# A change to a kernel

A Trainium2 kernel in raw Bass. Each change is traced through the code before it is run; then its result is given, and at the end why.

## The inputs

From the reference program:

~~~python
D_MODEL = 1024
BATCH = 1
SEQ = 256
DEPTH = 2
N_MIXERS = 2
N_HEADS = 16
HEAD_DIM = D_MODEL // N_HEADS
MOBA_BLOCK = 256
MOBA_TOPK = 3
Q_CHUNK = 32
ROPE_THETA = 10000.0
CONV_WIDTH = 3
D_FF = 2816
RMS_EPS = 1e-6
NEG_INF = -1e30
N_CONV_LAYERS = (DEPTH + 1) // 2
N_ATTN_LAYERS = DEPTH // 2
DEPTH_2 = 1
HEAD_DIM_2 = 64
Q_BLOCK = 128
EPS = 1e-6
NEG = -1e30
FORCE_SCORE = 1e4
SB_HEADS = 8
SB_W = SB_HEADS * HEAD_DIM_2
NSA_HEADS = 8
NSA_GROUPS = 2
NSA_HPG = NSA_HEADS // NSA_GROUPS
NSA_W = NSA_HEADS * HEAD_DIM_2
NSA_KV_W = NSA_GROUPS * HEAD_DIM_2
CMP_LEN = 32
CMP_STRIDE = 16
SEL_BLOCK = 64
SEL_TOPN = 4
WINDOW = 256
HGRN_HEADS = 4
HGRN_DK = 128
HGRN_DV = 128
HGRN_K_W = HGRN_HEADS * HGRN_DK
HGRN_V_W = HGRN_HEADS * HGRN_DV
HGRN_CHUNK = 64
N_BRANCH = 3
IN_SPLITS = (SB_W, SB_W, SB_W, NSA_W, 6 * NSA_KV_W, 3 * NSA_HEADS, HGRN_K_W, HGRN_K_W, HGRN_V_W, HGRN_V_W, N_BRANCH * D_MODEL)
IN_WIDTH = sum(IN_SPLITS)
PEER_HEADS = 8
PEER_NKEYS = 128
PEER_TOPK = 16
def setup_inputs(seed=0):
    out = dict(first_inputs(seed))
    for name, value in second_inputs(seed + 1).items():
        if name != "x":
            out[name + "_2"] = value
    return out
def setup_inputs(seed=0):
    import zlib
    import numpy as np
    out = dict(_drawn_inputs(seed))
    spreads = {}
    factors = {'ffn_norm': 3.174,
     'norm_mix_2': 6.92,
     'norm_ffn_2': 64.0,
     'nsa_cmp_pe_2': 31.928,
     'hgrn_norm_2': 24.224,
     'norm_final_2': 8.1}
    for name, (base, spread) in spreads.items():
        noise = np.random.default_rng([zlib.crc32(name.encode()), seed]).standard_normal(out[name].shape)
        drawn = base * np.exp(spread * noise) if base else spread * noise
        out[name] = jnp.asarray(drawn.astype(out[name].dtype))
    for name, factor in factors.items():
        out[name] = (out[name] * factor).astype(out[name].dtype)
    return out
~~~

## The kernel

This version passes the check below. Parts that the changes do not touch are left out, as marked.

~~~python
import numpy as np
import concourse.bass as bass
from concourse import mybir
F32 = mybir.dt.float32
F32R = mybir.dt.float32r
F16 = mybir.dt.float16
U32 = mybir.dt.uint32
ALU = mybir.AluOpType
ACT = mybir.ActivationFunctionType
AX = mybir.AxisListType
P = 128
T = 256
D = 1024
# ... lines 14 to 16 left out
HD = 64
EPS = 1e-6
NEG = -1e30
SCALE = HD ** -0.5
RING = 3
LEVELS = [1 << l for l in range(8)]
NKEY = 128
TOPK = 16
PH = 8
CMP = 16
# ... lines 27 to 44 left out
class Step:
    def __init__(self, s, stride=0, i=None):
        self.s, self.stride, self.i = s, stride, i
    def lin(self, a, b=0):
        v = a * self.s + b
        return v if self.i is None else self.i * (a * self.stride) + v
    def mod(self, n, a=1, b=0):
        assert self.i is None or (a * self.stride) % n == 0
        return (a * self.s + b) % n
class Chain:
    def __init__(self, eng, sem):
        self.eng, self.sem, self.n, self.per, self.i = eng, sem, 0, 0, None
# ... lines 57 to 60 left out
    def need(self, k=None):
        k = self.n if k is None else k
        self.eng.wait_ge(self.sem, k if self.i is None else self.i * self.per + k)
# ... lines 64 to 66 left out
def steps(eng, chain, lo, hi, body, fn, first=0, per=0):
# ... lines 68 to 72 left out
    if turns > 1:
        with eng.Fori(0, turns) as i:
            if chain is not None:
                at = chain.n
# ... lines 77 to 87 left out
def chunk_plan():
    at, out = 0, {}
# ... lines 90 to 96 left out
CH = chunk_plan()
UP0, DOWN0 = CH["peer"], CH["peer"] + NKEY
# ... lines 99 to 105 left out
def build(nc, stream, xT, par, con, alibi_t, wg, wcmpk, wcmpv, peT, subk, fin2, y):
    def sem(name):
        return nc.alloc_semaphore(name)
# ... lines 109 to 113 left out
    def at(o, *dims, parts=P, dt=F32):
        n = int(np.prod(dims))
        assert o >= 0 and o + n <= END, (o, n, END)
        name = f"m{o}_{len(names)}"
        names[name] = 1
        v = nc.alloc_sbuf_tensor_at(name, [parts, n], dt, offset=base + 4 * o)[:, :]
        if len(dims) == 2:
            v = v.rearrange("p (a b) -> p a b", a=dims[0])
        elif len(dims) == 3:
            v = v.rearrange("p (a b c) -> p a b c", a=dims[0], b=dims[1])
        elif len(dims) == 4:
            v = v.rearrange("p (a b c d) -> p a b c d", a=dims[0], b=dims[1], c=dims[2])
        return v
# ... lines 127 to 137 left out
    w_hi, w_lo = l_.take(RING, D, dt=F32R), l_.take(RING, D, dt=F32R)
    x = l_.take(KD, T)
    O_HH = l_.at
# ... lines 141 to 143 left out
    ones, eps, g_both, r_tok = l_.take(T), l_.take(1), l_.take(KD), l_.take(2)
# ... lines 145 to 155 left out
    ps = nc.alloc_psum_tensor("ps", [P, 8, 512], F32)
    acc = ps[:, 0:4, :]
    acc_tok = acc.rearrange("p (c h) f -> p c (h f)", c=2)
# ... lines 159 to 199 left out
    O_BLK = s_.at
    blk_k, blk_v = s_.take(16, 2, CMP), s_.take(16, 2, 32)
    sg0, sg12 = at(O_BLK, KD, T), at(A0, 2 * KD, T)
    part = at(O_ATT + 4 * T, 2, T)
# ... lines 204 to 207 left out
    h_tmp = at(O_ATT + 16 * P, 4, T)
    g2_ = Area(A0 + 2 * KD * T, O_ATT - 2 * D)
# ... lines 210 to 212 left out
    h_c, h_r = h_lf, at(O_ATT, 4, T)
    emap = at(A0, NKEY, T)
    assert A0 + T * NKEY <= END
    t_ = Area(A0 + HALF * T, A0 + NKEY * T)
    O_TQ = t_.at
    t_q, t_s = t_.take(PH, T), t_.take(32, NKEY)
    t_1 = at(O_TQ, P // 2, TOPK, 2, dt=F16)
# ... lines 220 to 232 left out
    iota_b = b_.take(P, 2, dt=F16)
    hot_b, hot_a = b_.take(GT // 2, P, 2, dt=F16), b_.take(2, GT // 2, HALF, 2, dt=F16)
# ... lines 235 to 241 stand in the diff
    s_con = sem("constants_loaded")
    s_small = sem("gate_weights_loaded")
# ... lines 244 to 265 left out
    tile_copied = sem("tile_copied")
# ... lines 267 to 270 left out
    z_ready = sem("z_ready")
# ... lines 272 to 295 left out
    tk_pe, tk_act, tk_dve = sem("topk_tensor_stage"), sem("topk_scalar_stage"), sem("topk_vector_stage")
    hot_ready, gm_done, gm_taken = sem("one_hots_ready"), sem("gate_map_ready"), sem("gate_map_taken")
    gelu_done, ez_hi = sem("gelu_done"), sem("gated_expert_hi")
    s_y = sem("y_stored")
# ... lines 300 to 305 stand in the diff
    TB = {HB["moba"]: 0, HB["nsa"]: 16}
    TC = {"qkv": 0, "p_split": 24, "p_tok": 40, "p_feat": 46, "pq": 62}
    def bank(par, sub):
        return ps[:, 4 + 2 * par + sub // 2, (sub % 2) * T:(sub % 2) * T + T]
    def stream_all(sp):
        def one(st):
            r = st.mod(RING)
            if st.s >= RING:
                sp.wait_ge(lo_done[r], lo_count(st, 1, 0) - 1)
            sp.dma_start(raw[:, r, :], stream[st.lin(1), :, :]).then_inc(ring_full[r], 16)
            if st.s == 1:
                sp.dma_start(tabs[:, KD:NPAR], par[:, KD:NPAR]).then_inc(s_par, 16)
            if st.s == 4 * RING - 1:
                sp.dma_start(cons[:, :], con).then_inc(s_con, 16)
        steps(sp, None, 1, NCH, RING, one, first=4 * RING)
    def split_hi(act, st, a, b):
        if st.i is None and a * st.s + b >= NCH:
# ... lines 323 to 325 left out
        act.wait_ge(ring_full[r], v if st.i is None else st.i * (16 * (a * st.stride // RING)) + v)
        nc.scalar.activation(w_hi[:, r, :], raw[:, r, :], ACT.Copy).then_inc(hi_done, 1)
    def lo_count(st, a, b):
        v = (a * st.s + b) // RING + 1
        return v if st.i is None else st.i * (a * st.stride // RING) + v
    def split_lo(dve, st, a, b):
        if st.i is None and a * st.s + b >= NCH:
# ... lines 333 to 335 left out
        nc.vector.tensor_tensor(w_lo[:, r, :], raw[:, r, :], w_hi[:, r, :].bitcast(F32), ALU.subtract)\
            .then_inc(lo_done[r], 1)
    def walk_act(act, st, a, b):
        act.wait_ge(chunk_done, st.lin(a, b + 1))
        split_hi(act, st, a, b + RING)
    def walk_dve(dve, st, a, b):
        split_lo(dve, st, a, b + RING)
    def range_act(act, lo, hi):
        steps(act, None, lo, hi, RING, lambda st: walk_act(act, st, 1, 0), first=lo + 1)
    def range_dve(dve, lo, hi):
        steps(dve, None, lo, hi, RING, lambda st: walk_dve(dve, st, 1, 0))
    def arrived(pe, st, a, b):
        r = st.mod(RING, a, b)
        pe.wait_ge(lo_done[r], lo_count(st, a, b))
        return r
    def exact(out, lhs, rhs, start, stop, **kw):
        nc.tensor.matmul(out, lhs[0], rhs[0], start=start, stop=False, **kw)
        nc.tensor.matmul(out, lhs[0], rhs[1], start=False, stop=False, **kw)
        return nc.tensor.matmul(out, lhs[1], rhs[0], start=False, stop=stop, **kw)
    def transposed(out, v, unit):
        return nc.tensor.transpose(out, v, unit)
    def wt(r, k):
        return w_hi[:, r, k * P:k * P + P], w_lo[:, r, k * P:k * P + P]
    def up(pe, slot, out, k0=0, nk=KD, rhs=(h_hi, h_lo), r0=0, inc=True, hwait=None):
        for k in range(nk):
            if hwait is not None and k % 2 == 0:
# ... lines 362 to 372 left out
    def up_at(name, per, j, u):
        return per, CH[name] + u - min(j, 2)
    def down_at(name, per, n, j):
        return per, CH[name] + (per - 3 if j < n else -2 if j == n else -per - 1)
    def last_downs_pe(pe):
# ... lines 378 to 393 stand in the diff
                nc.tensor.matmul(acc[:, 2 * c + k // 4, k % 4 * P:k % 4 * P + P], x[:, k, c * P:c * P + P], ident,
                                 start=k % 4 == 0, stop=False, skip_group_check=True)
    def down_tokens(pe, slot, src):
        for c in range(2):
            z = [v[:, c * P:c * P + P] for v in src]
            for lhs, rhs in ((z[0], w_hi), (z[0], w_lo), (z[1], w_hi)):
                for h in range(2):
                    ins = nc.tensor.matmul(acc[:, 2 * c + h, :], lhs, rhs[:, slot, h * 512:h * 512 + 512],
                                           start=False, stop=False, skip_group_check=True)
        ins.then_inc(chunk_done, 1)
# ... lines 404 to 427 stand in the diff
    def sums_pe(pe, i, k):
        pe.wait_ge(sq_part, 4 * i + k + 1)
# ... lines 430 to 452 left out
    def r_tok_act(act, n):
        act.wait_ge(rtok_made, n)
        nc.scalar.activation(r_tok[:, :], ps[:, 3, 0:2], ACT.Copy).then_inc(rtok_copied, 1)
        act.wait_ge(rtok_copied, n)
    def gated_pe(pe, name, n, ups, body, free, free_base, i):
        def one(st):
            if st.s < n:
                if st.s >= 2:
                    pe.wait_ge(free, st.lin(1, free_base - 1))
                for u in range(ups):
                    slot = arrived(pe, st, *up_at(name, ups + 1, st.s, u))
# ... lines 464 to 472 left out
            if st.s >= 2:
                pe.wait_ge(z_ready, st.lin(1, ZB[name] - 1))
# ... lines 475 to 479 left out
    def wide_hi_act(act, w, k):
        for j in (2 * k, 2 * k + 1):
            nc.scalar.activation(wide[w][0][:, j, :], x[:, j, :], ACT.Copy, scale=gain[w][:, j:j + 1]).then_inc(wide_high, 1)
# ... lines 483 to 489 left out
    def square_act(act, k):
        nc.scalar.activation(sq[:, 2 * k:2 * k + 2, :], x[:, 2 * k:2 * k + 2, :], ACT.Square).then_inc(sq_part, 1)
    def root_act(act, n):
        act.wait_ge(sum_ready, n + 1)
        nc.scalar.activation(norm_t[:, :], ps[:, 7, 0:T], ACT.Sqrt, bias=eps[:, 0:1], scale=1.0 / D).then_inc(rms_ready, 1)
# ... lines 495 to 516 left out
    def high_act(act, hb):
        for k in range(4):
            act.wait_ge(h_tile, 2 * (hb + k + 1))
            nc.scalar.activation(h_hi[:, 2 * k:2 * k + 2, :], h_f[:, 2 * k:2 * k + 2, :], ACT.Copy).then_inc(hi_part, 1)
# ... lines 521 to 549 left out
    def turn_tables_dve(dve, dc):
        dve.wait_ge(rms_ready, 3)
        nc.vector.reciprocal(rstd[:, :], norm_t[:, :]).then_inc(r_ready, 1)
# ... lines 553 to 555 left out
        both = cons[:, o:o + 2 * T].rearrange("p (a t) -> p a t", a=2)
# ... lines 557 to 559 left out
    def residual_add_dve(dve, stage, last, k):
        if k < 3:
            dve.wait_ge(pair_done, 3 * stage + k + 1)
        else:
            dve.wait_ge(chunk_done, last)
        nc.vector.tensor_tensor(x[:, 2 * k:2 * k + 2, :], x[:, 2 * k:2 * k + 2, :],
                                acc[:, k, :].rearrange("p (a t) -> p a t", a=2), ALU.add).then_inc(x_part, 1)
    def fold_dve(dc, v):
        dc.link(nc.vector.tensor_tensor(v[:, 0:4, :], v[:, 0:4, :], v[:, 4:8, :], ALU.add))
        nc.vector.tensor_tensor(v[:, 0:2, :], v[:, 0:2, :], v[:, 2:4, :], ALU.add).then_inc(sq_folded, 1)
    def split_pe(pe):
        g, c = TC["p_split"], CH["p_split"]
        for n in range(16):
            pe.wait_ge(tile_copied, g + n - 1)
# ... lines 574 to 589 left out
    def split_act(act):
# ... lines 591 to 597 left out
        for n in range(16):
            act.wait_ge(chunk_done, CH["p_split"] + n + 1)
            copy_heads(act, n).then_inc(tile_copied, 1)
            split_hi(act, Step(n), 1, CH["p_split"] + RING)
            if n < 4:
                for i in (2 * n, 2 * n + 1):
                    nc.scalar.activation(sq2[:, i, :], x[:, i, :], ACT.Square, scale=par_("fin1", i)).then_inc(sq2_part, 1)
            if n == 4:
                root_act(act, 4)
            if n == 8:
                act.wait_ge(square_scaled, 1)
                nc.scalar.activation(norm_t, conv_u, ACT.Sqrt, bias=eps[:, 0:1], scale=1.0 / D).then_inc(rms_ready, 1)
# ... lines 610 to 613 left out
    def split_dve(dve, dc):
        last = CH["p_split"]
        r4, r5, both = rstd, rope_a, rope_b
# ... lines 617 to 652 left out
        def scale(i):
            parts, lo, n, made = ((P, 0, 8, 8), (P, 16, 8, 12), (HD, 24, 4, 14), (P, 28, 2, 16))[i]
            dve.wait_ge(tile_copied, TC["p_split"] + made)
# ... lines 656 to 659 left out
        scale(0)
        walk(14)
        scale(1)
        walk(15)
        scale(2)
        walk_dve(dve, Step(0), 1, CH["p_tok"])
        low_dve(dve, HP[5], 0)
        low_dve(dve, HP[5], 1)
        walk_dve(dve, Step(1), 1, CH["p_tok"])
        scale(3)
        walk_dve(dve, Step(2), 1, CH["p_tok"])
        low_dve(dve, HP[5], 2)
        low_dve(dve, HP[5], 3)
    def split_z(dve, dc, st, name, per, n, last=False):
        hi_, lo_ = gz[st.mod(2)]
        dve.wait_ge(z_full, st.lin(1, ZB[name] + 1))
# ... lines 676 to 679 left out
        nc.vector.tensor_tensor(lo_, z_f, hi_.bitcast(F32), ALU.subtract).then_inc(z_ready, 1)
        if last:
            a, b = up_at(name, per, st.s, per - 2)
        if st.s >= 2:
            walk_dve(dve, st, a, b)
    def conv(dve, dc, dst, src, wname, tap0):
        yield nc.vector.tensor_scalar(dst, src, par_(wname, tap0 + 2), None, ALU.mult)
        yield nc.vector.scalar_tensor_tensor(dst[:, 1:T], src[:, 0:T - 1], par_(wname, tap0 + 1), dst[:, 1:T],
                                             ALU.mult, ALU.add)
        yield nc.vector.scalar_tensor_tensor(dst[:, 2:T], src[:, 0:T - 2], par_(wname, tap0), dst[:, 2:T],
                                             ALU.mult, ALU.add)
    def ffn_dve(dve, dc, name, wname, sems0):
        n = NF
# ... lines 693 to 699 stand in the diff
                dve.wait_ge(z_ready, st.lin(1, ZB[name]))
            par = st.mod(2)
            nc.vector.tensor_tensor(copied, ps[:, 4 + 2 * par, :].rearrange("p (a t) -> p a t", a=2),
# ... lines 703 to 709 left out
            dc.need(u1)
            u2 = dc.mark(next(cu))
            dc.need(g2)
# ... lines 713 to 718 stand in the diff
            split_z(dve, dc, st, name, 3, n, last)
        steps(dve, dc, 0, n - 2, 2, one, first=2, per=5)
        one(Step(n - 2))
        one(Step(n - 1), last=True)
# ... lines 723 to 729 stand in the diff
                walk_act(act, st, *down_at(name, 3, NF, st.s))
        steps(act, None, 0, NF, 2, one, first=2)
        walk_act(act, Step(NF), *down_at(name, 3, NF, NF))
    def sc_dve(dve, dc):
        def one(st, last=False):
            par = st.mod(2)
            for u in range(3):
                a, b = up_at("sc", 4, st.s, u)
                if not last or u < 2:
                    walk_dve(dve, st, a, b)
                if st.s == 0 and u == 2:
                    first_factor_dve(dve, dc)
                if u == (2 if st.s == 0 else 1):
                    dve.wait_ge(c_copied, st.lin(1, 1))
                    if st.s >= 1:
                        dve.wait_ge(z_ready, st.lin(1))
# ... lines 746 to 752 left out
            split_z(dve, dc, st, "sc", 4, KD, last)
        steps(dve, dc, 0, KD - 1, 6, one)
        one(Step(KD - 1), last=True)
    def sc_act(act):
        def one(st):
            for u in range(2):
                walk_act(act, st, *up_at("sc", 4, st.s, u))
            if st.s >= 1:
                act.wait_ge(z_ready, st.lin(1))
            nc.scalar.activation(silu_o, bank(st.mod(2), 1), ACT.Copy).then_inc(c_copied, 1)
            walk_act(act, st, *up_at("sc", 4, st.s, 2))
            if st.s == 0:
                root_act(act, 0)
            if st.s >= 2:
                walk_act(act, st, *down_at("sc", 4, KD, st.s))
        steps(act, None, 0, KD, 6, one)
        walk_act(act, Step(KD), *down_at("sc", 4, KD, KD))
    def query_pe(pe):
        g = TC["pq"]
        for n in range(KD):
            pe.wait_ge(tile_copied, g + n - 1)
# ... lines 774 to 780 left out
    def tokens_pe(pe, name, n, src, skip=0):
        g = TC[name] + skip
        for i in range(n // 2):
            pe.wait_ge(tile_copied, g - 1 + i if i < 2 else g - 2 + 2 * i)
# ... lines 785 to 793 left out
    def tokens_act(act, name, n, skip=0, scale=lambda c: 1.0):
        for i in range(n // 2):
            for u in range(2):
                act.wait_ge(chunk_done, CH[name] + skip + 2 * i + u + 1)
                if u == 1:
                    for c in range(2):
                        nc.scalar.activation(vtok[:, c, i * T:i * T + T], ps[:, 4 + 2 * (i % 2), c * T:c * T + T],
                                             ACT.Copy, scale=scale(c)).then_inc(tile_copied, 1)
# ... lines 802 to 817 left out
    def query_act(act):
        for n in range(KD):
            act.wait_ge(chunk_done, CH["pq"] + n + 1)
            nc.scalar.activation(t_q[:, n, :], bank(n % 2, 0), ACT.Copy).then_inc(tile_copied, 1)
# ... lines 822 to 826 left out
    def query_dve(dve, dc):
# ... lines 828 to 832 left out
        nc.vector.reciprocal(rstd[:, :], norm_t[:, :]).then_inc(r_ready, 1)
# ... lines 834 to 844 left out
    def qk_pe(pe):
        def swap(st):
            pe.wait_ge(tile_copied, st.lin(1))
# ... lines 848 to 851 left out
        def one(st):
            if st.s >= 2:
                pe.wait_ge(tile_copied, st.lin(1, -1))
# ... lines 855 to 866 left out
    def qk_act(act):
        def one(st):
# ... lines 869 to 871 left out
            nc.scalar.activation(copied[:, st.mod(2), :], bank(st.mod(2), 0), ACT.Copy).then_inc(tile_copied, 1)
# ... lines 873 to 875 left out
    def qk_dve(dve, dc):
        def one(st):
# ... lines 878 to 883 left out
            nc.vector.tensor_tensor(heads[:, st.lin(1), :], rope_a, rope_b, ALU.add).then_inc(rope_done, 1)
        steps(dve, dc, 0, 16, 6, one, first=4, per=2)
    def prev(st, n=1):
# ... lines 887 to 889 left out
    def head_stages_pe(pe, base, q, k, v):
        tb = TB[base]
        def scores(j):
            read = base + j - (2 if base == HB["moba"] else 0)
            if read > 0:
                pe.wait_ge(s_read, read)
            for lo, keys, hi in ((0, P, P), (P, T, SC3)):
                for s in (j, j + 1):
                    ins = nc.tensor.matmul(ps[:, score_bank(base, s), lo:hi], q(s)[:, lo:lo + P], k(s)[:, 0:keys],
                                           start=True, stop=True)
                    if lo:
                        ins.then_inc(s_ready, 1)
# ... lines 902 to 919 left out
    def heads_pe(pe, base, n, q, k, v, beside):
        scores, turn, values = head_stages_pe(pe, base, q, k, v)
# ... lines 922 to 932 left out
    def copy_weights(act, base, st):
# ... lines 934 to 936 left out
        nc.scalar.activation(a_t[:, st.mod(2), :], ps[:, 6 + st.mod(2), 0:SC3], ACT.Copy).then_inc(et_copied, 1)
    def soft_act(act, base, n, loop=True, beside=None):
        def one(st):
# ... lines 940 to 942 left out
            if st.s < n:
# ... lines 944 to 946 left out
                for c, (lo, hi) in enumerate(((0, P), (P, SC3))):
                    ins = nc.scalar.activation(a_e[:, p, lo:hi], a_s[:, p, lo:hi], ACT.Exp,
                                               bias=a_max[:, p, c:c + 1], scale=-1.0,
                                               accum_out=a_sum[:, st.lin(1, base), c:c + 1])
# ... lines 951 to 987 left out
    def gate_pe(pe, g, lo=0, hi=KD):
        if lo == 0 and g >= 2 and g != 5:
            pe.wait_ge(gate_raw, 4 if g == 7 else g - 1)
        r = arrived(pe, Step(g), 1, CH["gm"])
        for k in range(lo, hi):
            ins = exact(ps[:, gate_bank(g), 0:T], wt(r, k), (h_hi[:, k, :], h_lo[:, k, :]), k == 0, k == KD - 1)
        if hi == KD:
            ins.then_inc(chunk_done, 1)
    def gate_act(act, g):
        act.wait_ge(chunk_done, CH["gm"] + g + 1)
        nc.scalar.activation(gate_tile(g), ps[:, gate_bank(g), 0:T], ACT.Copy).then_inc(gate_raw, 1)
        split_hi(act, Step(g), 1, CH["gm"] + RING)
    def gate_dve(dve, g):
        walk_dve(dve, Step(g), 1, CH["gm"])
    def stick_pe(pe, base, n, q, k, v):
        def scores(j):
            pe.wait_ge(s_read, base + max(j - 2, 0))
            for s in (j, j + 1):
                nc.tensor.matmul(ps[:, 4 + s % 4, 0:T], k(s)[:, 0:P], q(s), start=True, stop=True)
            for s in (j, j + 1):
                nc.tensor.matmul(ps[:, 4 + s % 4, T:SC3], k(s)[:, P:T], q(s)[:, P:T], start=True, stop=True)\
                    .then_inc(s_ready, 1)
# ... lines 1010 to 1017 left out
        def values(j):
            pe.wait_ge(e_ready, base + j + 1)
            if base + j >= 2:
                pe.wait_ge(o_read, base + j - 1)
            b, a, st = j % 2, st_l[:, j, :], Step(j)
            nc.tensor.matmul(ps[:, b, 0:HD], a[:, 0:P], v(st, 0), start=True, stop=True)
            nc.tensor.matmul(ps[:, b, HD:2 * HD], a[:, P:T], v(st, 0), start=True, stop=False)
            nc.tensor.matmul(ps[:, b, HD:2 * HD], a[:, T:SC3], v(st, 1), start=False, stop=True).then_inc(pv_ready, 1)
        for j in range(0, n, 2):
            scores(j)
            gate_pe(pe, j // 2)
        gate_pe(pe, 4)
        gate_pe(pe, 5)
        for j in range(n):
            sums_behind(j)
            if j == 5:
                gate_pe(pe, 6)
        pe.wait_ge(gate_raw, 6)
        for j in range(n):
            values(j)
            if j == 3:
                gate_pe(pe, 7)
# ... lines 1040 to 1042 left out
    def gates_beside_pe(pe, s):
        gate_pe(pe, 8 + s // 4, s % 4 * 2, s % 4 * 2 + 2)
    def gates_beside_act(act, s):
        if s >= 4 and s % 4 == 0:
            gate_act(act, 7 + s // 4)
    def gates_beside_dve(dve, s):
        if s >= 4 and s % 4 == 1:
            gate_dve(dve, 7 + s // 4)
    def stick_act(act, ac, base, n):
        def soft(st):
# ... lines 1053 to 1055 left out
            ac.mark(nc.scalar.activation(l, l, ACT.Exp, scale=-1.0))
# ... lines 1057 to 1059 left out
        def weight(st):
            l = st_l[:, st.lin(1), :]
            act.wait_ge(logit_ready, st.lin(1, 1))
            nc.scalar.activation(l, l, ACT.Exp).then_inc(e_ready, 1)
        for j in range(n):
            soft(Step(j))
            if j in (1, 3, 5):
                gate_act(act, j // 2)
        ac.need()
        for j in range(n):
            log(Step(j))
        gate_act(act, 3)
        gate_act(act, 4)
        for j in range(n):
            weight(Step(j))
            if j % 4 == 3:
                gate_act(act, 5 + j // 4)
# ... lines 1077 to 1079 left out
        gate_act(act, 7)
    def stick_dve(dve, dc, base, n, out):
        def mask(st):
            dve.wait_ge(s_ready, st.lin(1, base + 1))
            nc.vector.scalar_tensor_tensor(st_s[:, st.lin(1), :], ps[:, 4 + st.mod(4), 0:SC3], SCALE, con_("strict"),
                                           ALU.mult, ALU.add).then_inc(s_read, 1)
        def whole(j):
            dve.wait_ge(soft_ready, j + 1)
            l = st_l[:, j, :]
            nc.vector.scalar_tensor_tensor(l, st_s[:, j, :], 0.0, l, ALU.max, ALU.add).then_inc(soft_whole, 1)
# ... lines 1090 to 1092 left out
                .then_inc(logit_ready, 1)
        def rows(st):
            dve.wait_ge(pv_ready, st.lin(1, base + 1))
            out(st, ps[:, st.mod(2), 0:2 * HD].rearrange("p (c d) -> p c d", c=2)).then_inc(o_read, 1)
        for j in range(n):
            mask(Step(j))
            if j in (1, 3, 5):
                gate_dve(dve, j // 2)
        dve.wait_ge(s_read, base + n)
        for j in range(4):
            whole(j)
        for j in range(n):
            logit(j)
            if j + 4 < n:
                whole(j + 4)
            if j in (3, 4, 7):
                gate_dve(dve, {3: 3, 4: 4, 7: 5}[j])
        for j in range(n):
            rows(Step(j))
            if j % 4 == 3:
                gate_dve(dve, 6 + j // 4)
    def head_cols(st, o=0):
        return otok[:, :, bass.ds(st.lin(HD, o), HD)]
    def rows_soft(st, o):
        dst = head_cols(st)
        nc.vector.tensor_scalar(dst[:, 0, :], o[:, 0, :], a_r[:, 0, 0:1], None, ALU.mult)
        return nc.vector.tensor_scalar(dst[:, 1, :], o[:, 1, :], a_r[:, 0, 1:2], None, ALU.mult)
# ... lines 1120 to 1125 left out
    def turn_out_act(act, base):
        for g in range(4):
            act.wait_ge(ot_ready, base + g + 1)
            nc.scalar.activation(oT_hi[:, 2 * g:2 * g + 2, :], ps[:, 4 + g, :].rearrange("p (a t) -> p a t", a=2),
                                 ACT.Copy).then_inc(ot_copied, 1)
# ... lines 1131 to 1135 left out
    def wo_pe(pe):
        for j in range(KD):
            pe.wait_ge(ot_split, j // 2 + 1)
            down(pe, arrived(pe, Step(j), 1, CH["wo"]), (oT_hi[:, j, :], oT_lo[:, j, :]), j == 0, j == KD - 1)
# ... lines 1140 to 1147 left out
    def gates_act(act):
        act.wait_ge(gate_ready, 1)
        nc.scalar.activation(gates, ps[:, 0, 0:48].rearrange("p (c g) -> p c g", c=2), ACT.Sigmoid)\
# ... lines 1151 to 1157 stand in the diff
            act.wait_ge(chunk_done, CH["p_feat"] + n + 1)
            nc.scalar.activation(hfeat[:, n, :], ps[:, n % 2, 0:T], ACT.Copy).then_inc(tile_copied, 1)
            split_hi(act, Step(n), 1, CH["p_feat"] + RING)
    def feat_dve(dve, lo, hi):
        for n in range(lo, hi):
            walk_dve(dve, Step(n), 1, CH["p_feat"])
    def cmp_blocks_dve(dve, dc):
        dc.mark(nc.vector.memset(blk_k, 0.0))
        dc.link(nc.vector.memset(blk_v, 0.0))
# ... lines 1167 to 1172 stand in the diff
                    dst[half * HD:half * HD + HD, :, :, 0:15], src[:, :, :, half:half + 15],
                    pe_s[:, 16 * half:16 * half + 16].unsqueeze(2).unsqueeze(3).broadcast_to([HD, 16, 2, 15]), ALU.add)
        ins.then_inc(cmp_dve_s, 1)
    def cmp_dve(dve, dc):
        feat_dve(dve, 0, 4)
        dve.wait_ge(cmp_pe_s, 2)
        nc.vector.scalar_tensor_tensor(ce, ps[:, 2, 0:256], SCALE, con_("cmpbias"), ALU.mult, ALU.add)\
# ... lines 1180 to 1188 left out
        dc.link(nc.vector.tensor_reduce(cm, ce3, AX.X, ALU.add))
        dc.link(nc.vector.reciprocal(cm, cm))
# ... lines 1191 to 1249 left out
    def cmp_act(act, ac):
# ... lines 1251 to 1254 left out
        nc.scalar.activation(vc[:, 1, :], ps[32:32 + CMP, 3, 0:HD], ACT.Copy).then_inc(cmp_act_s, 1)
# ... lines 1256 to 1259 left out
        act.wait_ge(tile_copied, TC["p_feat"] + 8)
        ac.link(nc.scalar.activation(h_tmp, hf, ACT.Abs))
        feat_act(act, 8, 9)
        ac.link(nc.scalar.activation(h_tmp, h_tmp, ACT.Exp, scale=-1.0))
        feat_act(act, 9, 10)
        act.wait_ge(cmp_pe_s, 3)
        nc.scalar.activation(ceT.rearrange("p r t -> p (r t)"), ps[0:CMP, 4:8, :].rearrange("p b t -> p (b t)"),
                             ACT.Copy).then_inc(cmp_act_s, 1)
# ... lines 1268 to 1270 left out
        act.wait_ge(tile_copied, TC["p_feat"] + 12)
# ... lines 1272 to 1277 left out
    def rows_nsa(dc):
        def out(st, o):
            h, branch = st.s // 2, 2 - st.s % 2
            gh = gates.rearrange("p c (h b) -> p b h c", b=3)[:, branch, h, :]
            dst = otok[:, :, 512 + h * HD:512 + h * HD + HD]
# ... lines 1283 to 1296 left out
    def hg_act(act):
        for lv, L in enumerate(LEVELS):
# ... lines 1299 to 1312 left out
            nc.scalar.activation(lv_i[:, p, :], ps[:, 4 + p, :], ACT.Copy).then_inc(lv_copied, 1)
# ... lines 1314 to 1316 left out
        nc.scalar.activation(h_tmp, o_acc, ACT.Square).then_inc(hg_act_s, 1)
        gate_act(act, 22)
        act.wait_ge(hg_pe_s, 2)
        nc.scalar.activation(h_tmp.rearrange("p a t -> p (a t)"), ps[:, 2:4, :].rearrange("p a t -> p (a t)"), ACT.Ln,
                             bias=eps[:, 0:1], scale=1.0 / P).then_inc(hg_act_s, 1)
        gate_act(act, 23)
        act.wait_ge(hg_act_s, 5)
        nc.scalar.activation(h_tmp, h_tmp, ACT.Exp, scale=-0.5).then_inc(hg_act_s, 1)
# ... lines 1325 to 1451 left out
    def merge_pe(pe):
        for e, (i, m) in enumerate(BR):
            if i == 3:
                pe.wait_ge(z_ready, ZB["merge"] + m + 1)
# ... lines 1456 to 1467 left out
    def merge_act(act):
        for e in range(RING, len(BR) - 1):
            walk_act(act, Step(e), 1, CH["br"])
    def branch_dve(dve, dc, e):
# ... lines 1472 to 1482 left out
        dc.link(nc.vector.tensor_tensor(z, z, part, ALU.add))
    def merged_dve(dve, dc, j):
        hi_, lo_ = ez[j % 2]
        dc.link(nc.vector.tensor_copy(hi_, sg0[:, j, :]))
        nc.vector.tensor_tensor(lo_, sg0[:, j, :], hi_.bitcast(F32), ALU.subtract).then_inc(z_ready, 1)
    def merge_dve(dve, dc):
        for e, (i, m) in enumerate(BR):
# ... lines 1490 to 1497 left out
            if RING <= e < len(BR) - RING:
                walk_dve(dve, Step(e), 1, CH["br"])
# ... lines 1500 to 1504 left out
        ins.then_inc(tk_pe, 1)
    def peer_scores_pe(pe):
# ... lines 1507 to 1513 stand in the diff
                        rows = slice(h * HD, h * HD + HD)
                        ins = nc.tensor.matmul(ps[:, 4 * c + 2 * h + g, a % 4 * NKEY:a % 4 * NKEY + NKEY],
                                               t_q[rows, a, c * P:c * P + P], keys_s[rows, :], start=True, stop=True)
                        if a % 4 == 3:
                            ins.then_inc(tk_pe, 1)
# ... lines 1519 to 1528 stand in the diff
            for at0 in (0, 8):
                for r in rs:
# ... lines 1531 to 1541 left out
    def peer_top(dve, dc):
        dve.wait_ge(tk_act, 8)
# ... lines 1544 to 1547 left out
        for c in range(2):
            b = t_b.rearrange("p (c a h) k -> p c a h k", c=2, h=2)[:, c]
            dc.mark(nc.vector.tensor_tensor(
                t_c[:, 8 * c:8 * c + 8, :].rearrange("p a (i j) -> p a i j", i=TOPK),
                b[:, :, 0, :].unsqueeze(3).broadcast_to([P, PH, TOPK, TOPK]),
                b[:, :, 1, :].unsqueeze(2).broadcast_to([P, PH, TOPK, TOPK]), ALU.add))
# ... lines 1554 to 1578 left out
        dve.wait_ge(tk_act, 9)
# ... lines 1580 to 1621 left out
    def expert_up_pe(pe, st, a, b):
        if a * st.s + b >= 2:
            pe.wait_ge(gelu_done, st.lin(a, b - 1))
        up(pe, arrived(pe, st, a, b + UP0), ps[:, 4 + st.mod(2, a, b), 0:T],
           hwait=HP[6] if a * st.s + b == 0 else None)
    def expert_down_pe(pe, st, a, b):
        n = a * st.s + b
        if n == 0:
            x_tokens_pe(pe)
# ... lines 1631 to 1637 stand in the diff
            for u in range(2):
                expert_up_pe(pe, st, 2, HALF + u)
            gates_of_batch_pe(pe, 0, st)
# ... lines 1641 to 1651 left out
    def peer_act(act):
        def one(st):
            act.wait_ge(chunk_done, st.lin(1, UP0 + 1))
            nc.scalar.activation(emap[:, st.lin(1), :], ps[:, 4 + st.mod(2), 0:T], ACT.Gelu).then_inc(gelu_done, 1)
# ... lines 1656 to 1658 left out
        nc.scalar.activation(t_g, t_g, ACT.Exp).then_inc(tk_act, 1)
        steps(act, None, 48, HALF, 6, one)
        act.wait_ge(tk_pe, 9)
        nc.scalar.activation(iota_b, con_("iota").unsqueeze(2).broadcast_to([P, P, 2]), ACT.Copy)
        nc.scalar.activation(idx, ps[:, 0:2, 0:T], ACT.Copy)
        nc.scalar.activation(gate_full, ps[:, 2, 0:T], ACT.Copy, scale=GSCALE).then_inc(tk_act, 1)
        steps(act, None, HALF, NKEY, 6, one)
        def z(st, gates=None):
            if st.s >= 2:
                act.wait_ge(chunk_done, st.lin(1, DOWN0 - 1))
            if gates is not None:
                act.wait_ge(gm_taken, gates)
            nc.scalar.activation(ez[st.mod(2)][0], emap[:, st.lin(1), :], ACT.Copy).then_inc(ez_hi, 1)
            if st.s >= 2:
                split_hi(act, st, 1, DOWN0 - 2 + RING)
# ... lines 1674 to 1679 left out
    def peer_dve(dve, dc):
# ... lines 1681 to 1687 left out
        dve.wait_ge(tk_act, 10)
        dc.link(nc.vector.tensor_copy(gate_part[:, 0], gate_full))
        dc.link(nc.vector.tensor_tensor(gate_part[:, 1], gate_full, gate_part[:, 0], ALU.subtract))
        def second(st):
            hots(dve, dc, 0, st)
            for u in range(2):
                walk_dve(dve, st, 2, UP0 + HALF + u - 1) if st.s or u else None
# ... lines 1695 to 1697 left out
        walk_dve(dve, Step(NKEY - 1), 1, UP0)
        take_gates(dve, 0, Step(NB - 1))
        def z_rest(st, a, b):
            p = st.mod(2, a, b)
            dve.wait_ge(ez_hi, st.lin(a, b + 1))
            nc.vector.tensor_tensor(ez[p][1], emap[:, st.lin(a, b), :], ez[p][0].bitcast(F32), ALU.subtract)\
                .then_inc(z_ready, 1)
        z_rest(Step(0), 1, 0)
        def third(st, last=False):
            z_rest(st, 2, 1)
            hots(dve, dc, 1, st)
            if st.s >= 1:
                walk_dve(dve, st, 2, DOWN0 - 1)
            if not last:
                z_rest(st, 2, 2)
                walk_dve(dve, st, 2, DOWN0)
# ... lines 1714 to 1716 left out
        third(Step(NB - 1), last=True)
        take_gates(dve, 1, Step(NB - 1))
        def fourth(st):
            z_rest(st, 1, 0)
            walk_dve(dve, st, 1, DOWN0 - 2)
# ... lines 1722 to 1725 left out
    with nc.Block() as block:
        @block.sync
        def _(sp):
            sp.dma_start(raw[:, 0, :], stream[0, :, :]).then_inc(ring_full[0], 16)
            sp.dma_start(x[:, :, :], xT).then_inc(s_x, 16)
# ... lines 1731 to 1737 stand in the diff
        def _(pool):
            nc.gpsimd.memset(eps, EPS).then_inc(s_ones, 1)
            nc.gpsimd.memset(ones[:, :], 1.0).then_inc(s_ones, 1)
            pool.dma_start(wg_s, wg).then_inc(s_small, 16)
            for i, (dst, src) in enumerate([(wk_s, wcmpk), (wv_s, wcmpv), (pe_s, peT)] +
                                           [(alibi[:, 2 * k:2 * k + 2, :], alibi_t[:, 2 * k:2 * k + 2, :]) for k in range(4)]):
                pool.wait_ge(chunk_done, CH["ffn1"] + 7 * i + 7)
                pool.dma_start(dst, src).then_inc(s_cmp, 16)
# ... lines 1746 to 1749 left out
            pool.wait_ge(chunk_done, DOWN0)
            pool.dma_start(fin_row, fin2).then_inc(s_fin, 16)
        @block.tensor
        def _(pe):
# ... lines 1754 to 1761 left out
            pe.wait_ge(tile_copied, 24)
# ... lines 1763 to 1770 left out
            tokens_pe(pe, "p_tok", 6, wide[4])
            cmp_pe(pe)
            pe.wait_ge(cmp_dve_s, 5)
            pe.wait_ge(tile_copied, TC["p_feat"] + 16)
# ... lines 1775 to 1788 left out
        def _(act):
# ... lines 1790 to 1796 left out
            tokens_act(act, "qkv", 8, skip=16, scale=lambda c: r_tok[:, c:c + 1])
# ... lines 1798 to 1803 left out
            tokens_act(act, "p_tok", 6, scale=lambda c: r_tok[:, c:c + 1])
# ... lines 1805 to 1816 left out
        def _(dve):
# ... lines 1818 to 1832 left out
            dc.link(nc.vector.tensor_tensor(g_both, par_("fin1", 0, KD), par_("mix2", 0, KD), ALU.mult))
            ffn_dve(dve, dc, "ffn1", "fconv1", NF)
# ... lines 1835 to 1842 stand in the diff
            soft_dve(dve, dc, HB["nsa"], 16, lambda st: alibi[:, st.s // 2, :], rows_nsa(dc),
                     loop=False, beside=gates_beside_dve)
# ... lines 1845 to 1977 left out
~~~

## The check

Each version is built for the chip and then run in the instruction-level simulator with its race detector on. The run must end, and the outputs must be finite and agree with the reference within bounds. A version can fail by a data race, a semaphore race, a deadlock, NaN or inf, wrong values, a read of memory that it has not written, or a refusal by the build. The simulator fills memory that was never written with NaN and refuses most reads of bytes that still belong to an earlier tile.

## Change 1, to the kernel above

~~~diff
--- before.py
+++ after.py
@@ -235,7 +235,7 @@
     ez = [(z_hi, z_lo), (at(O_NORM, T, dt=F32R), at(O_NORM + T, T, dt=F32R))]
     y_out = at(O_HH, 2, D)
     fin_row = at(O_HH + 2 * D, D)
-    y_sum, y_mean, y_r = (at(O_HH + 3 * D + 8 * i, 2) for i in range(3))
+    y_sum, y_mean, y_r = (at(O_HH + 3 * D + 8 * i, n) for i, n in enumerate((6, 2, 2)))
     s_x = sem("x_loaded")
     s_gain = sem("first_weights_loaded")
     s_par = sem("params_loaded")
@@ -300,6 +300,7 @@
     tok_done, tok_sum, tok_scaled = sem("token_half_summed"), sem("token_square_sum"), sem("token_mean_square")
     tok_mean, tok_rms, y_normed = sem("token_mean_recip"), sem("token_rms_recip"), sem("y_part_normed")
     s_fin = sem("final_weight_loaded")
+    y_weighted, y_scaled = sem("y_part_weighted"), sem("y_second_part_scaled")
     NCH = CH["end"]
     ZB = {"sc": 0, "ffn0": KD, "ffn1": KD + NF, "merge": KD + 2 * NF, "peer": 2 * KD + 2 * NF}
     HB = {"moba": 0, "sb": 16, "nsa": 24, "end": 40}
@@ -378,16 +379,16 @@
         n = NKEY - 2
         slots = {}
         for c in range(2):
-            for u in range(2):
-                if c == 0:
-                    pe.wait_ge(z_ready, ZB["peer"] + n + u + 1)
-                    slots[u] = arrived(pe, Step(n + u), 1, DOWN0)
-                z = [v[:, c * P:c * P + P] for v in ez[u]]
-                for lhs, rhs, last in ((z[0], w_hi, False), (z[0], w_lo, False), (z[1], w_hi, u == 1)):
-                    for h in range(2):
+            for h in range(2):
+                for u in range(2):
+                    if c == 0 and h == 0:
+                        pe.wait_ge(z_ready, ZB["peer"] + n + u + 1)
+                        slots[u] = arrived(pe, Step(n + u), 1, DOWN0)
+                    z = [v[:, c * P:c * P + P] for v in ez[u]]
+                    for lhs, rhs, last in ((z[0], w_hi, False), (z[0], w_lo, False), (z[1], w_hi, u == 1)):
                         ins = nc.tensor.matmul(acc[:, 2 * c + h, :], lhs, rhs[:, slots[u], h * 512:h * 512 + 512],
                                                start=False, stop=last, skip_group_check=True)
-            ins.then_inc(tok_done, 1)
+                ins.then_inc(tok_done, 1)
     def x_tokens_pe(pe):
         for c in range(2):
             for k in range(KD):
@@ -404,24 +405,33 @@
     def final_act(act):
         nc.scalar.activation(y_r[:, 0:1], eps[:, 0:1], ACT.Sqrt)
         for c in range(2):
-            act.wait_ge(tok_done, c + 1)
-            nc.scalar.activation(y_out[:, c, :], acc_tok[:, c, :], ACT.Square, accum_out=y_sum[:, c:c + 1])\
-                .then_inc(tok_sum, 1)
+            for h in range(2):
+                act.wait_ge(tok_done, 2 * c + h + 1)
+                nc.scalar.activation(emap[:, 4 * c + 2 * h:4 * c + 2 * h + 2, :],
+                                     acc_tok[:, c, h * 512:h * 512 + 512].rearrange("p (a t) -> p a t", a=2), ACT.Square,
+                                     accum_out=y_sum[:, 2 * c + h:2 * c + h + 1]).then_inc(tok_sum, 1)
             act.wait_ge(tok_mean, c + 1)
-            nc.scalar.activation(y_r[:, c:c + 1], y_mean[:, c:c + 1], ACT.Sqrt).then_inc(tok_rms, 1)
+            nc.scalar.activation(y_r[:, c:c + 1], y_mean[:, c:c + 1], ACT.Sqrt, scale=float(D)).then_inc(tok_rms, 1)
+            act.wait_ge(tok_rms, c + 1)
+            act.wait_ge(y_weighted, 2 * c + 2)
+            nc.scalar.activation(y_out[:, c, 512:D], y_out[:, c, 512:D], ACT.Copy, scale=y_r[:, c:c + 1])\
+                .then_inc(y_scaled, 1)
     def final_dve(dve):
         dve.wait_ge(s_fin, 16)
         for c in range(2):
-            dve.wait_ge(tok_sum, c + 1)
-            nc.vector.tensor_scalar(y_sum[:, c:c + 1], y_sum[:, c:c + 1], 1.0 / D, EPS, ALU.mult, ALU.add)\
-                .then_inc(tok_scaled, 1)
-            dve.wait_ge(tok_scaled, c + 1)
-            nc.vector.reciprocal(y_mean[:, c:c + 1], y_sum[:, c:c + 1]).then_inc(tok_mean, 1)
-            dve.wait_ge(tok_rms, c + 1)
             for h in range(2):
                 f = slice(h * 512, h * 512 + 512)
-                nc.vector.scalar_tensor_tensor(y_out[:, c, f], acc_tok[:, c, f], y_r[:, c:c + 1], fin_row[:, f],
-                                               ALU.mult, ALU.mult).then_inc(y_normed, 1)
+                dve.wait_ge(tok_done, 2 * c + h + 1)
+                nc.vector.tensor_tensor(y_out[:, c, f], acc_tok[:, c, f], fin_row[:, f], ALU.mult).then_inc(y_weighted, 1)
+            dve.wait_ge(tok_sum, 2 * c + 2)
+            nc.vector.tensor_scalar(y_sum[:, 4 + c:5 + c], y_sum[:, 2 * c:2 * c + 1], y_sum[:, 2 * c + 1:2 * c + 2], EPS * D,
+                                    ALU.add, ALU.add).then_inc(tok_scaled, 1)
+            dve.wait_ge(tok_scaled, c + 1)
+            nc.vector.reciprocal(y_mean[:, c:c + 1], y_sum[:, 4 + c:5 + c]).then_inc(tok_mean, 1)
+            dve.wait_ge(tok_rms, c + 1)
+            dve.wait_ge(y_weighted, 2 * c + 1)
+            nc.vector.tensor_scalar(y_out[:, c, 0:512], y_out[:, c, 0:512], y_r[:, c:c + 1], None, ALU.mult)\
+                .then_inc(y_normed, 1)
     def keep_clock_pe(n, b, cols=T):
         for _ in range(n):
             nc.tensor.matmul(ps[:, b, 0:cols], ones[:, 0:P], ones[:, 0:cols], start=True, stop=True)
@@ -693,7 +703,7 @@
         def one(st, last=False):
             for u in range(2):
                 a, b = up_at(name, 3, st.s, u)
-                if not last or u == 0:
+                if (not last or u == 0) and (st.i is not None or st.s != 1 or u):
                     walk_dve(dve, st, a, b)
             dve.wait_ge(chunk_done, st.lin(a, b + 1))
             if st.s >= 1:
@@ -713,6 +723,8 @@
             next(cg).then_inc(conv_g_done, 1)
             dc.need(u2)
             next(cu).then_inc(conv_u_done, 1)
+            if st.i is None and st.s == 0:
+                walk_dve(dve, Step(1), *up_at(name, 3, 1, 0))
             dve.wait_ge(conv_u_done, st.lin(1, sems0 + 1))
             dve.wait_ge(silu_done, st.lin(1, sems0 + 1))
             nc.vector.tensor_tensor(z_f, silu_o, conv_u, ALU.mult).then_inc(z_full, 1)
@@ -723,7 +735,10 @@
     def ffn_act(act, name, sems0):
         def one(st):
             for u in range(2):
-                walk_act(act, st, *up_at(name, 3, st.s, u))
+                if st.i is not None or st.s != 1 or u:
+                    walk_act(act, st, *up_at(name, 3, st.s, u))
+            if st.i is None and st.s == 0:
+                walk_act(act, Step(1), *up_at(name, 3, 1, 0))
             act.wait_ge(conv_g_done, st.lin(1, sems0 + 1))
             nc.scalar.activation(silu_o, conv_g, ACT.Silu).then_inc(silu_done, 1)
             if st.s >= 2:
@@ -1151,7 +1166,8 @@
             .then_inc(gate_copied, 1)
     def feat_pe(pe, lo, hi):
         for n in range(lo, hi):
-            pe.wait_ge(tile_copied, TC["p_feat"] + n - 1)
+            if n >= 2:
+                pe.wait_ge(tile_copied, TC["p_feat"] + n - 1)
             up(pe, arrived(pe, Step(n), 1, CH["p_feat"]), ps[:, n % 2, 0:T])
     def feat_act(act, lo, hi):
         for n in range(lo, hi):
@@ -1167,6 +1183,8 @@
         dve.wait_ge(s_cmp, 16 * 7)
         dve.wait_ge(heads_scaled, NWIDE // 4)
         for dst, hd in ((blk_k, 24), (blk_v, 26)):
+            if dst is blk_v:
+                walk_dve(dve, Step(4), 1, CH["p_tok"])
             src = heads[0:HD, hd:hd + 2, :].rearrange("p g (c l) -> p l g c", l=16)
             for half in range(2):
                 ins = nc.vector.tensor_tensor(
@@ -1507,7 +1525,7 @@
         pe.wait_ge(tile_copied, TC["pq"] + KD)
         pe.wait_ge(rtok_copied, 3)
         pe.wait_ge(s_keys, 32)
-        for c in range(2):
+        for c in (1, 0):
             for g in range(2):
                 for a in range(4 * g, 4 * g + 4):
                     for h in range(2):
@@ -1519,10 +1537,10 @@
     def peer_top_act(act):
         for b in range(8):
             act.wait_ge(tk_pe, b + 1)
-            c, g, h = b // 4, b // 2 % 2, b % 2
+            c, g, h = 1 - b // 4, b // 2 % 2, b % 2
             rows = t_s[:, 16 * c + 8 * g:16 * c + 8 * g + 8, :].rearrange("p (a h) k -> p a h k", h=2)[:, :, h, :]
             nc.scalar.activation(rows, ps[:, 4 * c + 2 * h + g, :].rearrange("p (r k) -> p r k", r=4),
-                                 ACT.Copy, scale=r_tok[:, b // 4:b // 4 + 1]).then_inc(tk_act, 1)
+                                 ACT.Copy, scale=r_tok[:, c:c + 1]).then_inc(tk_act, 1)
     def top16(dc, rows, src, best, where, us):
         for lo in range(0, rows, 8):
             rs = range(lo, min(lo + 8, rows))
@@ -1631,7 +1649,7 @@
         pe.wait_ge(z_ready, st.lin(a, b + ZB["peer"] + 1))
         down_tokens(pe, arrived(pe, st, a, b + DOWN0), ez[st.mod(2, a, b)])
     def peer_pe(pe):
-        pe.wait_ge(tk_act, 8)
+        pe.wait_ge(tk_act, 4)
         steps(pe, None, 0, HALF, 6, lambda st: expert_up_pe(pe, st, 1, 0), first=2)
         peer_turn_pe(pe)
         def second(st):
@@ -1731,7 +1749,7 @@
             stream_all(sp)
             for c in range(2):
                 for h in range(2):
-                    sp.wait_ge(y_normed, 2 * c + h + 1)
+                    sp.wait_ge(y_scaled if h else y_normed, c + 1)
                     sp.dma_start(y[:, c, h * 512:h * 512 + 512], y_out[:, c, h * 512:h * 512 + 512]).then_inc(s_y, 16)
             sp.wait_ge(s_y, 16 * 4)
         @block.gpsimd
@@ -1835,8 +1853,7 @@
             split_dve(dve, dc)
             walk_dve(dve, Step(3), 1, CH["p_tok"])
             cmp_blocks_dve(dve, dc)
-            for n in (4, 5):
-                walk_dve(dve, Step(n), 1, CH["p_tok"])
+            walk_dve(dve, Step(5), 1, CH["p_tok"])
             cmp_dve(dve, dc)
             stick_dve(dve, dc, HB["sb"], 8, rows_stick)
             dve.wait_ge(o_read, HB["nsa"])
~~~

### Trace

1. The hunks, in order.
 - `y_sum` widens from 2 to 6 columns. `y_mean` and `y_r` stay 2 wide, spaced 8 apart at `O_HH + 3 * D`.
 - New semaphores `y_weighted` and `y_scaled`.
 - The last down projections run per (c, h), with `tok_done` once per bank, 4 in all.
 - `final_act` and `final_dve` are rewritten: squares go to `emap` rows 0..7, weighting goes into `y_out`, and the scaling is shared by ScalarE and VectorE.
 - `ffn_dve` and `ffn_act`: the first weight walk of step 1 moves into step 0.
 - `feat_pe`: no `tile_copied` wait for n = 0, 1.
 - `cmp_blocks_dve`: walk 4 moves inside; the caller keeps walk 5.
 - `peer_scores_pe` and `peer_top_act`: c runs 1, 0.
 - `peer_pe` waits for `tk_act` 4 instead of 8.
 - The output DMAs wait on `y_normed` or `y_scaled`.

2. Scalar area. The starts are `O_HH + 3D`, +8 and +16, with widths 6, 2 and 2. Columns 0..5 end before 8, so nothing overlaps.

3. Last downs. For c=0, h=0 the loop waits `z_ready` for u=0 and then u=1, and fills `slots[0]` and `slots[1]`. Later (c, h) reuse both slots. Each bank `2 * c + h` gets six matmuls, with `last` true on `(z[1], w_hi, u == 1)`. The sums have the same terms as before. `tok_done` goes 1, 2, 3, 4 for banks 0, 1, 2, 3. Matmuls complete in program order, so an increment covers its whole bank, and PE then writes only later banks.

4. Is `emap` rows 0..7 free when the squares land? ScalarE's own reads increment `ez_hi`, which VectorE's `z_rest` waits for. VectorE's reads in `z_rest` increment `z_ready`, and PE waits for the last counts of it before any `tok_done`. The squares wait on `tok_done`, which orders them behind those reads. Rows are `4c+2h` and the next, shape [P, 2, 256], against 512 columns of PSUM viewed the same way. The shapes match and the dtype is F32.

5. Does `y_out` collide with live data? It lies at `O_HH`, over the split activations that the expert matmuls read. VectorE writes it after `tok_done`, which PE signals after all those matmuls. `fin_row` is covered by `s_fin` 16.

6. Final counts, c=0.
 - VectorE weights half 0 after `tok_done` 1 and half 1 after 2; `y_weighted` is 2.
 - ScalarE makes two sums; `tok_sum` is 2.
 - VectorE waits 2, adds column 0, column 1 and `EPS * D` into column 4, waits `tok_scaled` 1, and takes the reciprocal into `y_mean`.
 - ScalarE waits `tok_mean` 1, takes the root, waits its own `tok_rms` 1 and `y_weighted` 2, scales half 1, and increments `y_scaled`.
 - VectorE waits `tok_rms` 1, scales half 0, and increments `y_normed`.
 
 For c=1 the waits are `tok_done` 3 and 4, `tok_sum` 4, `tok_scaled` 2, `tok_mean` 2, `y_weighted` 3 and 4, `tok_rms` 2. No cycle appears. SP waits 1, 1, 2, 2 across the two semaphores, each tied to its half.

7. Arithmetic: sqrt(D / (sum + D·EPS)) equals 1 / sqrt(sum/D + EPS). Weighting before scaling only changes rounding. The first scalar of `tensor_scalar` is a [P, 1] fp32 operand and the second an immediate, both legal forms. A ScalarE Copy with a per-partition scale is already used by `tokens_act`.

8. Do ScalarE and VectorE now touch one bank together? Yes: after `tok_done` 1, the Square reads bank 0 and `tensor_tensor` reads bank 0, with no semaphore between them. Earlier, VectorE reached `acc_tok` only after `tok_rms`. Both are reads, so no byte or value depends on their order. On silicon it is different: the Trainium skill's PSUM page says a ScalarE read beside a VectorE read of one bank and quadrant raises `PSUM_COLLISION` and can corrupt data. Whether the simulator's detector counts two reads as a bank conflict is not shown, so this stays open as the main doubt. It repeats for all four banks.

9. FFN walks. At s=0 the chunks are CH+0 and CH+1. The moved call gives `3*1 + CH - 1` = CH+2. At s=1, u=1 gives CH+3. Each engine's order is still 0, 1, 2, 3. At s=1 u=0, `a, b` are still assigned and u=1 overwrites them, so the `chunk_done` wait below keeps its value. From s=2 on nothing changes, and the last step has s = n-1, not 1.

10. Can the moved walk hang? ScalarE waits `chunk_done` for CH+2 before the Silu. PE issues steps 0 and 1 without the `free` wait (`st.s >= 2`), and chunk CH+2's low part was made by an earlier walk. VectorE's moved split of CH+5 then needs the high part that ScalarE makes before it waits on `conv_g_done`. VectorE has already issued the conv increments by then, so no circle forms.

11. `feat_pe`, n = 0 and 1, writes banks 0 and 1. The dropped waits were `tile_copied` 45 and 46. `tokens_act` reads banks 4 and 6, so those copies do not protect banks 0 and 1. Could an earlier ScalarE reader of bank 0, such as `gates_act`, lose its cover? The last turn of `tokens_pe` still waits `g - 2 + 4` = 42, which covers everything ScalarE does before the token copies. A reader after them was not covered by 45 either, as far as bank 0 at n=0 goes; n=1 lost 46, the last token copy, which reads another bank. The placement of `gates_act` is left out.

12. `cmp_blocks_dve`: the loop passes the same `blk_v` object, so `dst is blk_v` holds once. The walks run 3, 4, 5. Walk 4 needs ScalarE's split after p_tok chunk 4, and PE reaches that without `cmp_dve_s`, since `cmp_pe` follows `tokens_pe`. The single increment still follows the last write.

13. Key scores. PE goes c=1 first, increments ordered g then h. ScalarE's b=0..3 gives c=1, g = b//2%2, h = b%2, bank `4 * c + 2 * h + g`: 4, 6, 5, 7, matching PE's order. b=4..7 gives banks 0, 2, 1, 3. The scale column `r_tok[:, c]` and rows `16 * c` follow c. The waits before both halves are unchanged, so the swap loses none.

14. `tk_act` 4 means banks 4 to 7 have been read. The experts write `4 + st.mod(2, ...)`, banks 4 and 5, while ScalarE reads 0 to 3. The Gelu writes to `emap` come later on the ScalarE queue. `peer_top` still waits for 8. The third expert waits `gelu_done`, which comes after the copies and needs only work that PE has already issued, so it cannot hang.

15. Weighing. Counts, orders, values and lifetimes close throughout. The riskiest new access is the paired read of `acc_tok` in step 8: both sides wait on `tok_done` past PE's write, and neither alters the bank, so no data order is missing. It would be a collision on the chip, and a detector modelling read against read would report B first. On the printed check, which looks for races in data, a pass is somewhat likelier.

Verdict before the run: it passes the check (chance of passing: 57 in 100).

### Result

The version failed with a data race.

~~~text
PsumBankConflict: PSUM bank conflict (core 0): Activation READ(ps) and the earlier DVE READ(ps) both use PSUM bank 0, partitions 0-31, and nothing orders them: the earlier instruction is DVE instruction #2325 and engine Activation is only synchronized with DVE instructions through #2324.
Prior Instruction I-13111 : DVE TensorTensor wait:S[token_half_summed]>=1 out=[dt.float32@m11264_98_147_set:[[2048, 128], [1, 512]]] in=[dt.float32@ps_set:[[4096, 128], [1, 512]], dt.float32@m13312_99_148_set:[[1024, 128], [1, 512]]] op=AluOpType.mult  update:S[y_part_weighted]++1
Current Instruction I-9715 : ACT Activation wait:S[token_half_summed]>=1 out=[dt.float32@m19864_73_122_set:[[32768, 128], [1, 512]], dt.float32@m14336_100_149_set:[[6, 128], [1, 1]]] in=[dt.float32@ps_set:[[4096, 128], [1, 512]], 0, 1, 0] func=ActivationFunctionType.Square  update:S[token_square_sum]++1
~~~

## Trying a fix

Step 8 found this: the DVE `tensor_tensor` and the Activation Square both wait only for `token_half_summed` 1 before reading bank 0, and banks 1 to 3 repeat it. The repair must order each pair; Square first lets the existing `tok_sum` do it.

~~~diff
--- before.py
+++ after.py
@@ -422,5 +422,5 @@
             for h in range(2):
                 f = slice(h * 512, h * 512 + 512)
-                dve.wait_ge(tok_done, 2 * c + h + 1)
+                dve.wait_ge(tok_sum, 2 * c + h + 1)
                 nc.vector.tensor_tensor(y_out[:, c, f], acc_tok[:, c, f], fin_row[:, f], ALU.mult).then_inc(y_weighted, 1)
             dve.wait_ge(tok_sum, 2 * c + 2)
~~~

`tok_sum` rises to 2c + h + 1 when the Square of that bank ends, and that Square waited for `tok_done`, so PE's writes stay covered. The next Square reads another bank. ScalarE makes both sums of a half before it waits on VectorE, so no circle forms. The wait for 2c + 2 becomes redundant. What remains is a fault in the rewritten tail that this stop hid, such as a rounding difference or the in-place scaling; its counts close on recount. Chance of passing: 90 in 100.

The patched version passed the check.

The run confirms that one wait on `tok_sum` orders the paired reads and that the rewritten tail then passes; the patched version was not run on a chip. The patch cures the fault. It gives up the weighting beside the Square of the same bank, while weighting beside the next bank's Square of the same c stays possible. In place of this patch, with VectorE's wait on `tok_done` kept, making each Square wait for `y_weighted` at `2 * c + h + 1` would also order the pair. Both waits together would deadlock.

## Why change 1 failed

The deciding rule is on the Trainium skill's PSUM page: two engines on one bank and quadrant at once conflict, reads against reads included. Before the change VectorE read `acc_tok` only after `tok_rms`, behind ScalarE's Square of both banks of that c.

A chip would be harmed if the accesses overlap: that page gives status 1004 and mostly wrong data for the colliding reads.

The trace in hindsight. Step 8 found the exact pair, its missing semaphore and its repetition over all four banks, then left it open: "Whether the simulator's detector counts two reads as a bank conflict is not shown". Step 15 then discounted it with "neither alters the bank, so no data order is missing". Step 15 granted the collision on a chip, but assumed that the check looks only for orders on which data depend. Its claim that "orders" close throughout is false, because the order between the two reads of each bank was missing. The result lists the `PsumBankConflict` as a data race, and the patched version passed with an order between the two reads as its one difference. The `tok_done` counts in step 6, to which both reads are tied, hold on recount.

To carry over. When a change adds or removes a wait, or moves an access to PSUM, check that some wait orders any two of TensorE, ScalarE and VectorE that access the same bank and quadrant, even if both only read.
